# A change to a kernel

A Trainium2 kernel in raw Bass. Each change is traced through the code before it is run; then its result is given, and at the end why.

## The inputs

From the reference program:

~~~python
D_MODEL = 1024
BATCH = 1
SEQ = 256
DEPTH = 2
CHUNK = 64
Q_BLOCK = 128
N_MIXERS = 2
EPS = 1e-6
MLA_HEADS = 16
MLA_NOPE = 64
MLA_ROPE = 32
MLA_V = 64
MLA_Q_LORA = 384
MLA_KV_LORA = 256
MLA_IN = MLA_Q_LORA + MLA_KV_LORA + MLA_ROPE
ROPE_THETA = 10000.0
SSM_EXPAND = 2
D_INNER = SSM_EXPAND * D_MODEL
SSM_HEADDIM = 64
SSM_HEADS = D_INNER // SSM_HEADDIM
SSM_GROUPS = 4
SSM_HPG = SSM_HEADS // SSM_GROUPS
SSM_STATE = 128
SSM_CONV = 4
SSM_CHUNK = CHUNK
CONV_DIM = D_INNER + 2 * SSM_GROUPS * SSM_STATE
SSM_IN = D_INNER + CONV_DIM + SSM_HEADS
D_FF = 2816
N_EXPERTS = 8
TOP_K = 2
D_EXPERT = 2816
HEAD_DIM = 64
NSA_HEADS = 8
NSA_KV_GROUPS = 2
NSA_REP = NSA_HEADS // NSA_KV_GROUPS
CMP_LEN = 32
CMP_STRIDE = 16
CMP_HIDDEN = 128
SEL_BLOCK = 64
SEL_TOPK = 16
WINDOW = 512
MOBA_HEADS = 8
MOBA_BLOCK = 256
MOBA_TOPK = 3
NEG = -1e30
TINY = 1e-30
FORCE_BONUS = 1e4
NSA_WIDTH = NSA_HEADS * HEAD_DIM
NSA_KV_WIDTH = NSA_KV_GROUPS * HEAD_DIM
_drawn_inputs = setup_inputs
def setup_inputs(seed=0):
    out = dict(first_inputs(seed))
    for name, value in second_inputs(seed + 1).items():
        if name != "x":
            out[name + "_2"] = value
    return out
def setup_inputs(seed=0):
    import zlib
    import numpy as np
    out = dict(_drawn_inputs(seed))
    spreads = {}
    factors = {'mla_q_norm': 7.102,
     'ssm_conv_b': 4.017,
     'ssm_d': 2.676,
     'ffn1_norm_2': 8.0,
     'mix_norm_2': 8.0,
     'cmpk_pos_2': 8.0,
     'ffn2_norm_2': 8.0,
     'final_norm_2': 31.664,
     'cmpv_pos_2': 8.0}
    for name, (base, spread) in spreads.items():
        noise = np.random.default_rng([zlib.crc32(name.encode()), seed]).standard_normal(out[name].shape)
        drawn = base * np.exp(spread * noise) if base else spread * noise
        out[name] = __import__('jax').numpy.asarray(drawn.astype(out[name].dtype))
    for name, factor in factors.items():
        out[name] = (out[name] * factor).astype(out[name].dtype)
    return out
~~~

## The kernel

This version passes the check below. Parts that the changes do not touch are left out, as marked.

~~~python
import math
from contextlib import ExitStack
import numpy as np
import concourse.bass as bass
from concourse import mybir
F32 = mybir.dt.float32
F32R = mybir.dt.float32r
I32 = mybir.dt.int32
U32 = mybir.dt.uint32
ALU = mybir.AluOpType
ACT = mybir.ActivationFunctionType
AX = mybir.AxisListType
P = 128
S = 256
# ... lines 15 to 34 left out
def const_array():
# ... lines 36 to 53 left out
    co, si = tables(np.arange(S))
# ... lines 55 to 57 left out
    m = np.zeros((S, 16), np.float32)
    m[:, :NCMP] = end[None, :] <= np.arange(S)[:, None]
# ... lines 60 to 122 left out
        self.free = ()
def build(nc, A, out):
    with ExitStack() as ctx:
# ... lines 126 to 131 left out
        sizes = [("cst", cw), ("raw", NRAW * SLOTW), ("parts", NSPLIT * 2 * SLOTW), ("X", 2 * D), ("xn", 2 * D),
                 ("hTh", 8 * S), ("hTl", 8 * S), ("mod", 3 * D), ("grow", 2 * D), ("arena", ARENA), ("small", 1728),
# ... lines 134 to 148 left out
        hTh = view("hTh", "hTh", 8 * S, F32R).rearrange("p (k t) -> p k t", k=8)
        hTl = view("hTl", "hTl", 8 * S, F32R).rearrange("p (k t) -> p k t", k=8)
        hT = (hTh, hTl)
        hTf = view("hTf", "hTh", 8 * S)
# ... lines 153 to 155 left out
        AR = view("arena", "arena", ARENA)
        ARR = view("arenar", "arena", ARENA, F32R)
        sm = view("small", "small", 1728)
# ... lines 159 to 170 left out
        def walk(plans):
            PE, V, A_, SP, GP = (Queue(q, c) for q, c in zip(q_sem, (False, True, True, False, False)))
# ... lines 173 to 185 left out
            def small(w):
                a = smat[0]
                smat[0] += w
                assert smat[0] <= 1728
                return sm[:, a:a + w]
            class Item:
                pass
            class Stream:
# ... lines 194 to 198 left out
                def issue(self, n):
# ... lines 200 to 205 left out
                    dst = it.raw.rearrange("p (a b) -> p a b", a=shape[0]) if len(shape) == 2 else it.raw
                    SP.dma(lambda e, d=dst, s=src: e.dma_start(d, s), self.sems[n % k], *waits)
                    it.tok = (self.sems[n % k], 16 * (n // k + 1))
                    it.shape, it.split, it.w, it.dst, it.cut = shape, split, w, dst, False
                    self.items.append(it)
                    self.raw_free.append(None)
                def cut(self, n):
# ... lines 213 to 222 left out
                    ta = A_.op(lambda e: e.activation(hi, it.raw, ACT.Copy), it.tok,
                               *([self.part_free[m - k]] if m >= k else []), chain=False)
                    tv = V.op(lambda e: e.tensor_tensor(lo, it.raw, hi.bitcast(F32), ALU.subtract), ta, chain=False)
                    it.part = m
                    self.part_free.append(None)
                    self.raw_free[n] = tv
                    it.tok = tv
# ... lines 230 to 255 left out
                def load(self, src, shape, split):
                    n = len(self.seen)
                    self.seen.append((src, shape, split))
                    if self.plan is None:
                        it = Item()
                        z = self.raw[:, 0, 0:int(np.prod(shape))]
                        it.dst = z.rearrange("p (a b) -> p a b", a=shape[0]) if len(shape) == 2 else z
                        it.h = it.l = it.dst
# ... lines 264 to 302 left out
            def load_small(dst, src, *after):
                GP.dma(lambda e, d=dst, s=src: e.dma_start(d, s), s_small, *after)
                n_small[0] += 16
                return (s_small, n_small[0])
            def bcast(row, n):
                return row.rearrange("(a n) -> a n", a=1).to_broadcast([P, n])
# ... lines 309 to 311 left out
            condT = small(8)
# ... lines 313 to 315 left out
            for n, w in (("ada_b", 96), ("conv_w", 96), ("conv_b", 24), ("router", 64), ("cpos", 64)):
                gw[n] = small(w)
                t_sm = load_small(gw[n], A[n])
            for n in ("dt_bias", "a_log", "dskip"):
                gw[n] = small(32)
# ... lines 321 to 326 left out
            def tt_op(o, a, b, op, *after):
                return V.op(lambda e: e.tensor_tensor(o, a, b, op), *after)
            def ts_op(o, a, s1, s2, op0, op1, *after):
                if op1 is None:
                    return V.op(lambda e: e.tensor_scalar(o, a, s1, None, op0), *after)
                return V.op(lambda e: e.tensor_scalar(o, a, s1, s2, op0, op1), *after)
            def stt(o, a, s, b, op0, op1, *after):
                return V.op(lambda e: e.scalar_tensor_tensor(out=o, in0=a, scalar=s, in1=b, op0=op0, op1=op1), *after)
            def act(o, a, f, *after, **kw):
                return A_.op(lambda e: e.activation(o, a, f, **kw), *after)
            def vcopy(o, a, *after):
                return V.op(lambda e: e.tensor_copy(o, a), *after)
            ssq = small(8)
            msq = small(8)
            rst = small(8)
            nwt = small(8)
            warm = small(1)
            vv(lambda e: e.memset(warm, 1.0))
            A_.op(lambda e: e.activation(warm, warm, ACT.Copy), V.last())
            def rsqrt_of(m, r, u, t):
# ... lines 347 to 350 left out
                ts_op(u, u, -0.5, 1.5, ALU.mult, ALU.add)
                return tt_op(r, r, u, ALU.mult)
            def rsqrt(w, n, *after):
                t = ts_op(msq[:, 0:w], ssq[:, 0:w], 1.0 / n, EPS, ALU.mult, ALU.add, *after)
# ... lines 355 to 367 left out
            def split_out(h, l, psum, tok, *after):
                ta = act(h, psum, ACT.Copy, tok, *after)
                return tt_op(l, psum, h.bitcast(F32), ALU.subtract, ta)
            def to_T_part(src, dst, tt, k0, n, b, *after):
                t = transposes([src[:, tt, (k0 + j) * P:(k0 + j + 1) * P] for j in range(n)], b, *after)
                o = [d[:, k0:k0 + n, tt * P:(tt + 1) * P] for d in dst]
# ... lines 374 to 378 left out
            def to_T(src, dst, ktiles, *after):
                for tt in range(2):
                    ready = [after[tt]] if len(after) == 2 else after
                    for k0 in range(0, ktiles, 4):
                        tok = to_T_part(src, dst, tt, k0, min(4, ktiles - k0), next_bank(0, 8), *ready)
# ... lines 384 to 386 left out
            def rms(g, tg, gi, shift=None, to=None):
# ... lines 388 to 397 left out
                for tt in range(2):
                    r = rst[:, tt:tt + 1]
                    t = ts_op(msq[:, tt:tt + 1], ssq[:, 2 * tt:2 * tt + 1], ssq[:, 2 * tt + 1:2 * tt + 2], EPS,
                              ALU.add, ALU.add, sq[tt])
                    rsqrt_of(msq[:, tt:tt + 1], r, nwt[:, tt:tt + 1], t)
                    t = stt(to[:, tt, :], X[:, tt, :], r, g, ALU.mult, ALU.mult, tg, xn_read[0])
# ... lines 404 to 472 left out
            def ffn(wg, wu, wd, ready, evac, gate=None, nxt=None):
                hid = [ARR[:, i * 5632:(i + 1) * 5632].rearrange("p (f t) -> p f t", f=22) for i in range(2)]
                tmp = AR[:, 11264:12288].rearrange("p (f t) -> p f t", f=4)
# ... lines 476 to 478 left out
                def up(j):
                    bs = [banks[(2 * j + f) % 4] for f in range(2)]
                    for w, o in ((wg, 0), (wu, S)):
                        for k0 in (0, 4):
                            it = load(wview(w)[:, k0:k0 + 4, j * 256:j * 256 + 256], (4, 256))
                            def mm(e, it=it, o=o, k0=k0):
                                for f in range(2):
                                    for k in range(4):
                                        ws = tuple(x[:, k, f * P:(f + 1) * P] for x in (it.h, it.l))
                                        m = mm3(e, bs[f].t[:, o:o + S], ws, tuple(h[:, k0 + k, :] for h in hT),
# ... lines 489 to 494 left out
                    for f in range(2):
                        ft = 2 * j + f
                        b = bs[f]
                        ta = act(tmp[:, ft % 4, :], b.t[:, 0:S], ACT.Silu, t, *([hid_tok[ft - 4]] if ft >= 4 else []))
                        tv = tt_op(hf[:, ft % 4, :], tmp[:, ft % 4, :], b.t[:, S:2 * S], ALU.mult, ta)
                        b.free = (tv,)
                        ta = act(hid[0][:, ft, :], hf[:, ft % 4, :], ACT.Copy, tv)
                        hid_tok[ft] = tt_op(hid[1][:, ft, :], hf[:, ft % 4, :], hid[0][:, ft, :].bitcast(F32),
                                            ALU.subtract, ta)
# ... lines 504 to 544 left out
            def add_half(tt, h, b, t):
                x = X[:, tt, h * 512:(h + 1) * 512]
                return stt(x, b.t[:, :], 0.5, x, ALU.mult, ALU.add, t)
# ... lines 548 to 553 left out
            acols = small(96)
# ... lines 555 to 559 left out
            def ada_sum(it, n, k0):
                a = acc_ada[n % 2]
                for k in range(2):
                    s_ = condT[:, k0 + k:k0 + k + 1]
                    if k0 + k == 0:
                        t = ts_op(a, it.dst[:, k, :], s_, None, ALU.mult, None, it.tok, t_cond,
                                  *([col_mm[n - 2]] if n >= 2 else []))
                    else:
                        t = stt(a, it.dst[:, k, :], s_, a, ALU.mult, ALU.add, it.tok)
# ... lines 569 to 599 left out
            def mod_rows(i, half, parts):
                if 1 in parts:
                    g, tg, gi = load_row(bcast(A["norm_g"][i, half], D))
                for a in parts:
                    for h in range(2):
                        b = rows_bank()
                        o = 24 * (2 * i + half) + 8 * a + 4 * h
                        def mm(e, b=b, o=o):
                            for j in range(4):
                                m = e.matmul(b.t[:, j * P:(j + 1) * P], acols[:, o + j:o + j + 1].to_broadcast([P, P]),
# ... lines 610 to 613 left out
                        if a == 1:
                            t = stt(d, b.t[:, :], 1.0, g[:, h * 512:(h + 1) * 512], ALU.add, ALU.mult, t, tg)
# ... lines 616 to 629 left out
            def attention(jobs, mask, scale, W, ready, hooks={}):
# ... lines 631 to 635 left out
                def stage1(i):
                    q, k, v, o, g, add = jobs[i]
                    b = banks[i % 3]
                    def mm(e):
                        e.matmul(b.t[:, 0:P], q[:, 0:P], k[:, 0:P], start=True, stop=True, skip_group_check=True)
                        return e.matmul(b.t[:, P:384], q[:, P:S], k, start=True, stop=True, skip_group_check=True)
# ... lines 642 to 644 left out
                    tv = stt(s, b.t[:, 0:384], scale, mask, ALU.mult, ALU.add, t, *w)
                    b.free = (tv,)
# ... lines 647 to 652 left out
                    act(s[:, 0:P], s[:, 0:P], ACT.Exp, tm, *wr, bias=m[:, 0:1], accum_out=r[:, 0:1])
                    t_e[i] = act(s[:, P:384], s[:, P:384], ACT.Exp, bias=m[:, 1:2], accum_out=r[:, 1:2])
# ... lines 655 to 667 left out
                def stage3(i):
# ... lines 669 to 678 left out
                    for qt in range(2):
                        if add:
                            t = stt(o(qt), b.t[:, qt * 64:qt * 64 + 64], r2[:, qt:qt + 1], o(qt), ALU.mult, ALU.add, t_o[i])
                        else:
                            t = ts_op(o(qt), b.t[:, qt * 64:qt * 64 + 64], r2[:, qt:qt + 1], None, ALU.mult, None, t_o[i])
# ... lines 684 to 700 left out
            small_attn = (small(6), small(6), small(6))
            def mla():
                R = carve(q=3072, kv=4096, qT=4096, kT=4096, proj=1344, cn=1280, cT=1280)
# ... lines 704 to 707 left out
                proj = R["proj"].rearrange("p (t n) -> p t n", t=2)
# ... lines 709 to 712 left out
                posf, ang, kk, r0 = small(2), small(32), small(32), small(32)
                cs = [small(32), small(32)]
                vcopy(posf, posi[:, 0:2], t_small)
                for tt in range(2):
                    ts_op(ang[:, tt * 16:tt * 16 + 16], C["invf"], posf[:, tt:tt + 1], None, ALU.mult, None, t_in)
                MAGIC = float(1.5 * 2 ** 23)
                for shift, quarter, o in ((math.pi / 2, 0.25, cs[0]), (0.0, 0.0, cs[1])):
                    ts_op(kk, ang, 1.0 / (2 * math.pi), quarter, ALU.mult, ALU.add)
                    ts_op(kk, kk, MAGIC, None, ALU.add, None)
                    ts_op(kk, kk, MAGIC, None, ALU.subtract, None)
                    prev = ang
                    left = 2 * math.pi
                    for bits in (5, 13, 21, 29):
                        cpart = math.floor(left * 2 ** bits) / 2 ** bits
                        left -= cpart
                        stt(r0, kk, -cpart, prev, ALU.mult, ALU.add, A_.last())
                        prev = r0
                    ts_op(r0, r0, shift, 3.1415925, ALU.add, ALU.min)
                    t = ts_op(r0, r0, -3.1415925, None, ALU.max, None)
# ... lines 732 to 736 left out
                def ev(tt, c, n, b, t):
                    b.free = (act(proj[:, tt, c:c + n], b.t[:, 0:n], ACT.Copy, t),)
# ... lines 739 to 741 left out
                for (a, b_) in ((0, 384), (384, 640)):
                    for tt in range(2):
                        t = act(cn[:, tt, a:b_], proj[:, tt, a:b_], ACT.Square, tp, V.last(), accum_out=ssq[:, tt:tt + 1])
                    rsqrt(2, b_ - a, t)
                    for tt in range(2):
                        t = stt(cn[:, tt, a:b_], proj[:, tt, a:b_], rst[:, tt:tt + 1], qn[:, a:b_], ALU.mult, ALU.mult, tq)
# ... lines 748 to 750 left out
                tmp = krtmp
                vv(lambda e: e.memset(krt, 0.0))
                for tt in range(2):
                    a1, a2 = proj[:, tt, 640:656], proj[:, tt, 656:672]
                    rope_pair(a1, a2, cos[:, tt, :], sin[:, tt, :], kr[:, tt, 64:80], kr[:, tt, 80:96], tmp[:, 0:16], t_cs)
# ... lines 756 to 764 left out
                for tt in range(2):
                    qv = q[:, tt, :].rearrange("p (h d) -> p h d", h=16)
                    x1, x2 = qv[:, :, 64:80], qv[:, :, 80:96]
                    co = cos[:, tt, :].unsqueeze(1).to_broadcast([P, 16, 16])
                    si = sin[:, tt, :].unsqueeze(1).to_broadcast([P, 16, 16])
# ... lines 770 to 773 left out
                    tt_op(x1, u[0], u[1], ALU.subtract)
# ... lines 775 to 777 left out
                for h in range(0, 16, 2):
                    b = next_bank(0, 8)
                    t = transposes([q[:, tt, (h + j) * 96:(h + j + 1) * 96] for j in range(2) for tt in range(2)], b, tq)
                    ta = act(qT[0:96, h:h + 2, :], b.t[0:96, :].rearrange("p (h t) -> p h t", h=2), ACT.Copy, t)
                    b.free = (ta,)
                    b = next_bank(0, 8)
                    t = transposes([kv[:, tt, (h + j) * P:(h + j) * P + 64] for j in range(2) for tt in range(2)], b, tq)
                    tv = vcopy(kT[0:64, h:h + 2, :], b.t[0:64, :].rearrange("p (h t) -> p h t", h=2), t)
                    b.free = (tv,)
                b = next_bank(0, 8)
                t = transposes([kr[:, tt, :] for tt in range(2)], b, tkr)
                tv = vv(lambda e: e.tensor_copy(kT[64:96, :, :],
                                                b.t[64:96, 0:S].unsqueeze(1).to_broadcast([32, 16, S])), t)
                b.free = (tv,)
# ... lines 792 to 796 left out
                t = attention(jobs, C["chunk"], float(96) ** -0.5, W, [ta, tv])
# ... lines 798 to 808 left out
            def rope_pair(x1, x2, co, si, o1, o2, tmp, *after):
                tt_op(o1, x1, co, ALU.mult, *after)
                tt_op(tmp, x2, si, ALU.mult)
                tt_op(o1, o1, tmp, ALU.subtract)
                tt_op(o2, x1, si, ALU.mult)
                tt_op(tmp, x2, co, ALU.mult)
                return tt_op(o2, o2, tmp, ALU.add)
            krt = small(192)
            krtmp = small(16)
            def mamba():
                R = carve(zs=4096, xb=6144, xtm=4096, xdt=4096, L=1024, M=1024)
# ... lines 820 to 823 left out
                Lb, Mb = R["L"], R["M"]
                ub = [Lb[:, 0:259], Lb[:, 259:518]]
                yb = [modf[:, 0:256], modf[:, 256:512]]
                GT = hTf
# ... lines 828 to 835 left out
                for j in range(12):
                    bs = [next_bank(0, 8) for _ in range(2)]
                    for k0 in (0, 4):
                        it = load(wview(w_in)[:, k0:k0 + 4, 2048 + j * 256:2048 + j * 256 + 256], (4, 256))
                        def mm(e, bs=bs, it=it, k0=k0):
                            for f in range(2):
                                for k in range(4):
                                    ws = tuple(x[:, k, f * P:(f + 1) * P] for x in (it.h, it.l))
                                    m = mm3(e, bs[f].t[:, 0:S], ws, tuple(h[:, k0 + k, :] for h in hT),
# ... lines 845 to 851 left out
                    for f in range(2):
# ... lines 853 to 855 left out
                        ta = act(u[:, 3:259], b.t[:, 0:S], ACT.Copy, t, t_pad, *([t_u[ct - 2]] if ct >= 2 else []))
                        b.free = (ta,)
                        ts_op(y, u[:, 3:259], cwv[:, ct, 3:4], gw["conv_b"][:, ct:ct + 1], ALU.mult, ALU.add, ta,
                              *([t_s[ct - 2]] if ct >= 2 else []))
                        for k in range(2, -1, -1):
                            tv = stt(y, u[:, k:k + S], cwv[:, ct, k:k + 1], y, ALU.mult, ALU.add)
                        t_u[ct] = tv
                        if ct >= 1:
                            c1 = ct - 1
                            t_s[c1] = act(xb[:, c1, :], yb[c1 % 2], ACT.Silu, t_u[c1])
                t_s[23] = act(xb[:, 23, :], yb[1], ACT.Silu, t_u[23])
                t_xb = t_s[23]
                def evz(tt, c, n, b, t):
                    b.free = (act(zs[:, tt, c:c + n], b.t[:, 0:n], ACT.Silu, t),)
                gemm_tm(hT_lhs, 8, w_in, 0, 2048, th, evz)
                t_z = A_.last()
                dt, dA, acs, e1, e0 = small(64), small(64), small(64), small(32), small(32)
                s1, s2, s3 = small(64), small(64), small(64)
                def ev_dt(tt, c, n, b, t):
                    b.free = (tt_op(dt[:, tt * 32:(tt + 1) * 32], b.t[:, 0:32], gw["dt_bias"], ALU.add, t),)
                gemm_tm(hT_lhs, 8, w_in, 5120, 5152, th, ev_dt)
                flush((1, 1, 2))
                ts_op(s1, dt, -1.0, None, ALU.mult, None)
                t = tt_op(s1, s1, dt, ALU.min)
                ta = act(s1, s1, ACT.Exp, t)
                ts_op(s2, s1, 2.0, None, ALU.add, None, ta)
                vv(lambda e: e.reciprocal(s2, s2))
                tt_op(s1, s1, s2, ALU.mult)
                tt_op(s2, s1, s1, ALU.mult)
                vv(lambda e: e.memset(s3, 2.0 / 21.0))
                for k in range(9, -1, -1):
                    tt_op(s3, s3, s2, ALU.mult)
                    ts_op(s3, s3, 2.0 / (2 * k + 1), None, ALU.add, None)
                tt_op(s3, s3, s1, ALU.mult)
                stt(dt, dt, 0.0, s3, ALU.max, ALU.add)
                ta = act(gw["a_log"], gw["a_log"], ACT.Exp, t_small)
                for tt in range(2):
                    t_dA = stt(dA[:, tt * 32:(tt + 1) * 32], dt[:, tt * 32:(tt + 1) * 32], -1.0, gw["a_log"],
                               ALU.mult, ALU.mult, ta)
                b = next_bank(0, 8)
                def mm(e, b=b):
                    e.matmul(b.t[:, 0:64], C["triu"], dA, start=True, stop=True, skip_group_check=True)
# ... lines 898 to 903 stand in the diff
                t_e = act(e1, acs[:, 32:64], ACT.Exp)
                for tt in range(2):
                    for c0 in range(0, 16, 4):
                        b = next_bank(0, 8)
                        t = transposes([xb[:, c0 + j, tt * P:(tt + 1) * P] for j in range(4)], b, t_xb)
                        ta = act(xtm[:, tt, c0 * P:c0 * P + 512], b.t[:, :], ACT.Copy, t)
                        b.free = (ta,)
                def hv(a):
                    return a.rearrange("p (h d) -> p h d", d=64)
                def hb(a, n=32):
                    return a.unsqueeze(2).to_broadcast([P, n, 64])
                for tt in range(2):
                    tt_op(hv(xdt[:, tt, :]), hv(xtm[:, tt, :]), hb(dt[:, tt * 32:(tt + 1) * 32]), ALU.mult, ta)
                t_x = tt_op(hv(xw0), hv(xdt[:, 0, :]), hb(e0), ALU.mult, t_e, t_xb)
                t_G = []
                for g in range(4):
                    b = next_bank(0, 8)
                    def mm(e, g=g, b=b):
                        for j, (s_, t_) in enumerate(((0, 0), (1, 1), (0, 1))):
                            m = e.matmul(b.t[:, j * P:(j + 1) * P], xb[:, 16 + g, s_ * P:(s_ + 1) * P],
                                         xb[:, 20 + g, t_ * P:(t_ + 1) * P], start=True, stop=True, skip_group_check=True)
                        return m
                    t = PE.op(mm, t_xb, *b.free)
                    tt_op(GT[:, g * 384:g * 384 + 256].rearrange("p (a t) -> p a t", a=2),
                          b.t[:, 0:256].rearrange("p (a t) -> p a t", a=2),
                          C["triu"].unsqueeze(1).to_broadcast([P, 2, P]), ALU.mult, t)
                    t = vcopy(GT[:, g * 384 + 256:g * 384 + 384], b.t[:, 256:384])
                    b.free = (t,)
                    t_G.append(t)
                yT = [ARR[:, a:a + 4096].rearrange("p (k t) -> p k t", k=16) for a in (4096, 14336)]
                t_mm = {}
                ybank = {}
                units = [(tt, g, hh) for tt in range(2) for g in range(4) for hh in range(2)]
                t_M = {}
                t_L = {}
                def decay(u):
                    tt, g, hh = units[u]
                    b = banks[u % 2]
                    def mm(e):
                        for j in range(4):
                            h = tt * 32 + g * 8 + hh * 4 + j
                            m = e.matmul(b.t[:, j * P:(j + 1) * P], dA[:, h:h + 1].to_broadcast([P, P]), C["triu"],
                                         start=True, stop=True, skip_group_check=True)
                        return m
                    t = PE.op(mm, t_dA, *b.free)
                    L = Lb[:, (u % 2) * 512:(u % 2) * 512 + 512]
# ... lines 950 to 962 stand in the diff
                        ybank[(tt, g)] = banks[2 + (u // 2) % 2]
                    b = ybank[(tt, g)]
                    M = Mb[:, (u % 2) * 512:(u % 2) * 512 + 512]
                    def mm(e):
                        for j in range(4):
                            c = (hh * 4 + j) * 64
                            m = e.matmul(b.t[:, c:c + 64], M[:, j * P:(j + 1) * P],
                                         xdt[:, tt, g * 512 + c:g * 512 + c + 64], start=True, stop=True,
                                         skip_group_check=True)
                        return m
                    t_mm[u] = PE.op(mm, t_M[u], t_x, *b.free)
                    if hh == 0:
                        return
                    gs = slice(g * 512, (g + 1) * 512)
                    x8 = hv(xtm[:, tt, gs])
                    tt_op(x8, x8, hb(gw["dskip"][:, g * 8:g * 8 + 8], 8), ALU.mult, t_small)
                    t = tt_op(xtm[:, tt, gs], xtm[:, tt, gs], b.t[:, :], ALU.add, t_mm[u])
                    b.free = (t,)
                    if tt == 1:
                        bo = banks[4 + g % 2]
                        to = PE.op(lambda e: e.matmul(bo.t[:, :], GT[:, g * 384 + 256:g * 384 + 384], xw0[:, gs],
                                                      start=True, stop=True), t_x, *t_G, *bo.free)
                        t = tt_op(hv(xdt[:, 1, gs]), hv(bo.t[:, :]), hb(e1[:, g * 8:g * 8 + 8], 8), ALU.mult, to, t_e)
                        bo.free = (t,)
                        tt_op(xtm[:, tt, gs], xtm[:, tt, gs], xdt[:, 1, gs], ALU.add)
                    t = tt_op(xtm[:, tt, gs], xtm[:, tt, gs], zs[:, tt, gs], ALU.mult, t_z)
                    act(xdt[:, tt, gs], xtm[:, tt, gs], ACT.Square, t, accum_out=yss[:, tt * 4 + g:tt * 4 + g + 1])
                yss = ssq
                for u in range(len(units) + 1):
                    if u < len(units):
                        decay(u)
                    if u >= 1:
                        apply(u - 1)
                rsqrt(8, 512, A_.last())
                for tt in range(2):
                    for hf in range(2):
                        nrow, tn, ni = load_row(bcast(A["ssm_norm"][0, hf * D:(hf + 1) * D], D))
                        for gg in range(2):
                            g = 2 * hf + gg
                            gs = slice(g * 512, (g + 1) * 512)
                            t = stt(xtm[:, tt, gs], xtm[:, tt, gs], rst[:, tt * 4 + g:tt * 4 + g + 1],
# ... lines 1004 to 1015 left out
            def moe():
                R = carve(acc=2048, xc=4096, hc=1024, hcT=3072, ysb=1024, tmp=1024, Pm=512, Pg=512, PgT=512)
# ... lines 1018 to 1020 left out
                lg, mask, gate, pos = small(16), small(16), small(16), small(16)
                top, idf, w12, m1 = small(16), small(16), small(8), small(8)
                ta = act(rparts[:, 0:64], gw["router"], ACT.Copy, t_small)
                t_rp = tt_op(rparts[:, 64:128], gw["router"], rparts[:, 0:64].bitcast(F32), ALU.subtract, ta)
# ... lines 1025 to 1034 left out
                for tt in range(2):
# ... lines 1036 to 1041 left out
                    t = tt_op(wv[:, 1:2], t8[:, 1:2], t8[:, 0:1], ALU.subtract)
                    ta = act(wv[:, 1:2], wv[:, 1:2], ACT.Exp, t)
                    ts_op(wv[:, 0:1], wv[:, 1:2], 1.0, None, ALU.add, None, ta)
# ... lines 1045 to 1047 left out
                    ts_op(m1, C["iota8"], idf[:, tt * 8:tt * 8 + 1], None, ALU.is_equal, None)
                    ts_op(k8, C["iota8"], idf[:, tt * 8 + 1:tt * 8 + 2], None, ALU.is_equal, None)
                    ts_op(g8, k8, wv[:, 1:2], None, ALU.mult, None)
                    stt(g8, m1, wv[:, 0:1], g8, ALU.mult, ALU.add)
# ... lines 1052 to 1063 left out
                ts_op(m1[:, 0:1], m1[:, 0:1], float(P) + 0.5, None, ALU.is_gt, None)
# ... lines 1065 to 1087 left out
            def expert_pass(R, acc, ps, mask, gate, pos):
# ... lines 1089 to 1094 left out
                tmp = R["tmp"].rearrange("p (b n) -> p b n", b=2)
# ... lines 1096 to 1107 left out
                def one_hot(e):
                    s = e % 2
                    for tt in range(2):
                        c = tt * 8 + e
                        ts_op(Pm[:, s, tt, :], C["iota"][:, ps * P:(ps + 1) * P], pos[:, c:c + 1], mask[:, c:c + 1],
                              ALU.is_equal, ALU.mult, *([t_gm[e - 2], t_gt[e - 2]] if e >= 2 else []))
                        t_oh[e] = ts_op(Pg[:, s, tt, :], Pm[:, s, tt, :], gate[:, c:c + 1], None, ALU.mult, None)
                def gather(e):
# ... lines 1116 to 1127 left out
                    def gates():
                        t_gt[e] = transposes([Pg[:, s, 0, :], Pg[:, s, 1, :]], bT, t_oh[e])
                        t_pg[e] = act(PgT[:, s, :], bT.t[:, 0:S], ACT.Copy, t_gt[e], *([t_sc[e - 2]] if e >= 2 else []))
# ... lines 1131 to 1143 left out
                def up(e, j):
# ... lines 1145 to 1160 left out
                    tb = tmp[:, i % 2, 0:n]
                    ta = act(tb, bg.t[:, 0:n], ACT.Silu, t, *([t_h[i - 2]] if i >= 2 else []))
                    bg.free = (ta,)
                    t_h[i] = tt_op(hc[:, i % 2, 0:n], tb, bu.t[:, 0:n], ALU.mult, ta, *([t_hT[i - 2]] if i >= 2 else []))
# ... lines 1165 to 1172 left out
                def down(i):
# ... lines 1174 to 1187 left out
                    if j == 5:
                        for h in range(2):
                            ta = act(ysb[:, h * 512:(h + 1) * 512], by[h].t[:, :], ACT.Copy, t,
                                     *([t_sc[e - 1]] if e else []))
                            by[h].free = (ta,)
                        t_y[e] = ta
# ... lines 1194 to 1213 left out
            def mixer2(l):
                R = carve(z=2 * ZW, qaT=1024, qbT=1024, kbT=1024, ksT=512, kwT=512, fl=480, cmp=256, O=2048,
                          W=2304, tmp=1024, pc=256)
# ... lines 1217 to 1219 left out
                th = to_T(xn, hT, 8, *rms(g, tg, gi))
                cosd = C["cosd"].rearrange("p (t n) -> p t n", t=2)
                sind = C["sind"].rearrange("p (t n) -> p t n", t=2)
                gs = small_gs
                gsv = gs.rearrange("p (t h b) -> p t h b", t=2, b=3)
                u8 = R["tmp"][:, 0:512]
                zt = {}
                tk = {}
                def ev(tt, c, n, b, t):
                    if c >= 2840:
                        t = act(z[:, tt, c:c + n], b.t[:, 0:n], ACT.Sigmoid, t)
                    elif tt == 0:
                        t = act(z[:, tt, c:c + n], b.t[:, 0:n], ACT.Copy, t)
                    else:
                        t = vcopy(z[:, tt, c:c + n], b.t[:, 0:n], t)
                    zt[c, tt] = t
                    b.free = (t,)
                def proj(a, b_):
                    gemm_tm(hT_lhs, 8, A["w_in_2"][l], a, b_, th, ev)
                def add_v(f, *a):
                    fills.append(("v", lambda: f(*a)))
                def add_p(f, *a):
                    fills.append(("p", lambda b: f(b, *a)))
                def rope(name, c, nh, tt, chunk):
                    x = z[:, tt, c:c + nh * 64].rearrange("p (h d) -> p h d", h=nh)
                    u = u8[:, 0:nh * 64].rearrange("p (h d) -> p h d", h=nh)
                    for a, o in ((0, 32), (32, 0)):
                        tt_op(u[:, :, a:a + 32], x[:, :, o:o + 32],
                              sind[:, tt, a:a + 32].unsqueeze(1).to_broadcast([P, nh, 32]), ALU.mult, zt[chunk, tt])
                    tt_op(x, x, cosd[:, tt, :].unsqueeze(1).to_broadcast([P, nh, 64]), ALU.mult)
                    tk[name] = tt_op(x, x, u, ALU.add)
                def heads_T(b, name, c, dst, j0):
                    d = dst.rearrange("p (a t) -> p a t", t=S)
                    tp = transposes([z[:, tt, c + (j0 + j) * P:c + (j0 + j + 1) * P] for j in range(2) for tt in range(2)],
# ... lines 1254 to 1269 stand in the diff
                kcT = R["cmp"][:, 0:32]
                vcb = R["cmp"][:, 32:160]
                hid = R["cmp"][:, 160:190]
                kcb = u8[:, 0:128]
                ktm = u8[:, 128:256]
                cfl = R["fl"].rearrange("p (k g c) -> p k g c", k=16, g=2)
                cflat = R["fl"].rearrange("p (k n) -> p k n", k=16)
                names = (("cmpk_w1_2", "cmpk_w2_2"), ("cmpv_w1_2", "cmpv_w2_2"))
                def cmp_blocks(b, a):
                    c = 536 + 128 * a
                    tp = transposes([z[:, tt, c:c + P] for tt in range(2)], b, zt[512, 0], zt[512, 1])
                    bv = b.t[:, 0:S]
                    for l2 in range(2):
                        for g_ in range(2):
                            src = bass_strided(bv[g_ * 64:(g_ + 1) * 64, :], l2)
                            tv = tt_op(cfl[l2 * 64:(l2 + 1) * 64, :, g_, :], src,
                                       cp[l2 * 64:(l2 + 1) * 64, l, a, :].unsqueeze(2).to_broadcast([64, 16, NCMP]),
                                       ALU.add, tp, t_small, *([tk["w1"]] if a else []))
                    tk["fl"] = tv
                    b.free = (tv,)
                def cmp_w1(b, a):
                    its = [load(wview(A[names[a][0]][l])[:, k:k + 8, :], (8, 128), split=False) for k in (0, 8)]
                    def mm(e):
                        for k in range(16):
                            m = e.matmul(b.t[:, 0:2 * NCMP], its[k // 8].dst[:, k % 8, :], cflat[:, k, :],
                                         start=(k == 0), stop=(k == 15))
                        return m
                    t = tk["w1"] = PE.op(mm, *[it.tok for it in its], tk["fl"], *b.free)
                    for it in its:
                        done(it, t)
                    tk["hid"] = act(hid, b.t[:, 0:2 * NCMP], ACT.Gelu_apprx_tanh, t, *([tk["w2"]] if a else []))
                    b.free = (tk["hid"],)
                def cmp_w2(b, a):
                    w2t = load(A[names[a][1]][l], (64,), split=False)
                    def mm(e):
                        for g_ in range(2):
                            m = e.matmul(b.t[0:NCMP, g_ * 64:(g_ + 1) * 64], hid[:, g_ * NCMP:(g_ + 1) * NCMP],
                                         w2t.dst, start=True, stop=True, skip_group_check=True)
                        return m
                    t = tk["w2"] = PE.op(mm, w2t.tok, tk["hid"], *b.free)
                    done(w2t, t)
                    if a == 1:
                        tk["vc"] = vcopy(vcb[0:NCMP, :], b.t[0:NCMP, 0:128], t)
                        b.free = (tk["vc"],)
# ... lines 1314 to 1318 left out
                    for a_, o in ((0, 32), (32, 0)):
                        tt_op(u[:, :, a_:a_ + 32], x[:, :, o:o + 32],
                              C["csin"][0:NCMP, a_:a_ + 32].unsqueeze(1).to_broadcast([NCMP, 2, 32]), ALU.mult)
                    tt_op(x, x, C["ccos"][0:NCMP, :].unsqueeze(1).to_broadcast([NCMP, 2, 64]), ALU.mult)
                    tt_op(x, x, u, ALU.add)
                    kd = R["pc"].rearrange("p (g r n) -> p g r n", g=2, r=2)
                    for r in range(2):
                        tk["kd"] = vcopy(kd[0:NCMP, :, r, :], x)
                def cmp_kT(b):
# ... lines 1328 to 1332 left out
                    t = PE.op(mm, tk["kd"], *b.free)
                    kv_ = kcT.rearrange("p (g c) -> p g c", g=2)
                    tk["kc"] = vcopy(kv_[:, :, 0:NCMP], b.t[:, 0:32].rearrange("p (g c) -> p g c", g=2)[:, :, 0:NCMP], t)
                    b.free = (tk["kc"],)
                def half(ap, h):
                    return ap[(h % 2) * 64:(h % 2) * 64 + 64, :]
                qa = R["qaT"].rearrange("p (a t) -> p a t", t=S)
                qb = R["qbT"].rearrange("p (a t) -> p a t", t=S)
                kb = R["kbT"].rearrange("p (a t) -> p a t", t=S)
                ks = R["ksT"].rearrange("p (a t) -> p a t", t=S)
                kw = R["kwT"].rearrange("p (a t) -> p a t", t=S)
# ... lines 1344 to 1349 left out
                PcT = [R["tmp"][:, 0:512], R["tmp"][:, 512:1024]]
                def gates():
                    tk["gs"] = act(gs.rearrange("p (t n) -> p t n", t=2), z[:, :, 512:536], ACT.Sigmoid,
                                   zt[512, 0], zt[512, 1])
                def cmp_scores(b, r):
                    def mm(e):
                        for a in range(4):
                            h = 2 * a + r
                            for qt in range(2):
                                c = (a * 2 + qt) * 16
                                m = e.matmul(b.t[:, c:c + NCMP], half(qa[:, h // 2, :], h)[:, qt * P:(qt + 1) * P],
                                             half(kcT, h)[:, (h // 4) * 16:(h // 4) * 16 + NCMP], start=True, stop=True,
                                             skip_group_check=True)
                        return m
                    t = PE.op(mm, tk["kc"], tk["qaT"], *b.free)
                    bv = b.t[:, 0:128].rearrange("p (a t c) -> p a t c", a=4, t=2)
                    for qt in range(2):
                        t = stt(Pr[:, :, r, qt, 0:NCMP], bv[:, :, qt, 0:NCMP], 0.125,
                                cadd[:, qt, 0:NCMP].unsqueeze(1).to_broadcast([P, 4, NCMP]), ALU.mult, ALU.add, t)
                    b.free = (t,)
                def cmp_exp():
                    vv(lambda e: e.tensor_reduce(cmx, Pn, AX.X, ALU.max))
                    t = tt_op(Pn, Pn, cmx.unsqueeze(2).to_broadcast([P, 16, NCMP]), ALU.subtract)
                    tk["exp"] = act(Pn, Pn, ACT.Exp, t)
                def cmp_sum():
                    for qt in range(2):
                        tt_op(Pc[:, :, qt, 0:NCMP], Pc[:, :, qt, 0:NCMP],
                              cmul[:, qt, 0:NCMP].unsqueeze(1).to_broadcast([P, 8, NCMP]), ALU.mult, tk["exp"])
                    vv(lambda e: e.tensor_reduce(cmx, Pn, AX.X, ALU.add))
                    ts_op(cmx, cmx, TINY, None, ALU.max, None)
                    vv(lambda e: e.reciprocal(cmx, cmx))
                    cmv = cmx.rearrange("p (h t) -> p h t", t=2)
                    tt_op(cmv, cmv, gsv[:, :, :, 0].rearrange("p t h -> p h t"), ALU.mult, tk["gs"])
                    tk["pc"] = tt_op(Pn, Pn, cmx.unsqueeze(2).to_broadcast([P, 16, NCMP]), ALU.mult)
                def cmp_PT(b, i):
                    tp = transposes([Pn[:, 4 * i + j, :] for j in range(4)], b, tk["pc"])
                    tk["PT", i] = act(PcT[i % 2][0:NCMP, :], b.t[0:NCMP, :], ACT.Copy, tp,
                                      *([tk["PV", i - 2]] if i >= 2 else []))
                    b.free = (tk["PT", i],)
                def cmp_PV(b, i):
                    def mm(e):
                        for j in range(4):
                            g_ = (2 * i + j // 2) // 4
                            m = e.matmul(b.t[:, j * 64:(j + 1) * 64], PcT[i % 2][0:NCMP, j * P:(j + 1) * P],
                                         vcb[0:NCMP, g_ * 64:g_ * 64 + 64], start=True, stop=True, skip_group_check=True)
                        return m
                    t = tk["PV", i] = PE.op(mm, tk["PT", i], tk["vc"], *b.free)
# ... lines 1397 to 1434 stand in the diff
                def O_(c):
                    return lambda qt: O[:, qt, c:c + 64]
                def v_(c):
                    return lambda kt: z[:, kt, c:c + 64]
                jobs = []
                for k_, c, br in ((ks, 920, 1), (kw, 1176, 2)):
                    for h in range(8):
                        g_ = h // 4
                        jobs.append((half(qa[:, h // 2, :], h), half(k_[:, g_, :], h), v_(c + g_ * 64), O_(h * 64),
                                     gsv[:, :, h, br], True))
                for h in range(8):
                    jobs.append((half(qb[:, h // 2, :], h), half(kb[:, h // 2, :], h), v_(2328 + h * 64), O_(512 + h * 64),
                                 None, False))
                hooks = {18: lambda b, at: to_T_part(O, hT, 0, 0, 4, b, at[15]),
                         19: lambda b, at: tk.update(O0=to_T_part(O, hT, 1, 0, 4, b, at[15]))}
                t_att = attention(jobs, C["causal"], 0.125, R["W"],
                                  [tk[n] for n in ("qaT", "qbT", "kbT", "ksT", "kwT", "gs")]
                                  + [zt[c, tt] for c in (512, 1024, 2328) for tt in range(2)], hooks)
                def part(b, name, src, tt, k0, tok):
                    tk[name, tt] = to_T_part(src, hT, tt, k0, 4, b, tok)
                def ev_a(tt, c, n, b, t):
                    b.free = (tt_op(xn[:, tt, c:c + n], b.t[:, 0:n], z[:, tt, 2840 + c:2840 + c + n], ALU.mult, t,
                                    zt[2840 + c, tt]),)
                def ev_b(tt, c, n, b, t):
                    u = R["tmp"][:, 0:n]
                    t = tt_op(u, b.t[:, 0:n], z[:, tt, 3864 + c:3864 + c + n], ALU.mult, t, zt[3864 + c, tt])
                    b.free = (t,)
                    t = tt_op(xn[:, tt, c:c + n], xn[:, tt, c:c + n], u, ALU.add)
                    add_p(part, "m%d" % c, xn, tt, c // P, t)
                def ev_o(tt, c, n, b, t):
                    x = X[:, tt, c:c + n]
                    X_tok[tt, c // 512] = tt_op(x, x, b.t[:, 0:n], ALU.add, t)
                    b.free = (X_tok[tt, c // 512],)
                for tt in range(2):
                    add_p(part, "O", O, tt, 4, t_att)
                gemm_tm(hT_lhs, 4, A["w_branch_nsa_2"][l], 0, D, [tk["O0"]], ev_a)
                gemm_tm(parts_lhs(hT, 4), 4, A["w_branch_moba_2"][l], 0, D, lambda k: [tk["O", 0], tk["O", 1]], ev_b)
                gemm_tm(hT_lhs, 8, A["w_out_2"][l], 0, D,
                        lambda k: [tk["m%d" % c, tt] for c in ((0,) if k <= 4 else (0, 512)) for tt in range(2)],
# ... lines 1474 to 1476 left out
            small_gs = small(48)
            small_cm = small(16)
# ... lines 1479 to 1571 left out
~~~

## The check

Each version is built for the chip and then run in the instruction-level simulator with its race detector on. The run must end, and the outputs must be finite and agree with the reference within bounds. A version can fail by a data race, a semaphore race, a deadlock, NaN or inf, wrong values, a read of memory that it has not written, or a refusal by the build. The simulator fills memory that was never written with NaN and refuses most reads of bytes that still belong to an earlier tile.

## Change 1, to the kernel above

~~~diff
--- before.py
+++ after.py
@@ -898,6 +898,8 @@
                     return e.matmul(b.t[:, 64:96], C["ones"], dA[:, 0:32], start=True, stop=True, skip_group_check=True)
                 t = PE.op(mm, t_dA, *b.free)
                 vcopy(acs, b.t[:, 0:64], t)
+                nacs = small(64)
+                t_na = ts_op(nacs, acs, -1.0, None, ALU.mult, None)
                 tv = tt_op(e0, b.t[:, 64:96], acs[:, 0:32], ALU.subtract)
                 b.free = (tv,)
                 act(e0, e0, ACT.Exp, tv)
@@ -950,13 +952,12 @@
                     M = Mb[:, (u % 2) * 512:(u % 2) * 512 + 512]
                     for j in range(4):
                         h = tt * 32 + g * 8 + hh * 4 + j
-                        tv = ts_op(L[:, j * P:(j + 1) * P], b.t[:, j * P:(j + 1) * P], acs[:, h:h + 1], 0.0,
-                                   ALU.subtract, ALU.min, t)
-                    b.free = (tv,)
-                    ta = act(L, L, ACT.Exp, tv)
-                    t_M[u] = tt_op(M.rearrange("p (a t) -> p a t", a=4), L.rearrange("p (a t) -> p a t", a=4),
-                                   GT[:, g * 384 + tt * P:g * 384 + (tt + 1) * P].unsqueeze(1).to_broadcast([P, 4, P]),
-                                   ALU.mult, ta, *([t_mm[u - 2]] if u >= 2 else []))
+                        ta = act(L[:, j * P:(j + 1) * P], b.t[:, j * P:(j + 1) * P], ACT.Exp, t, t_na,
+                                 *([t_M[u - 2]] if u >= 2 else []), bias=nacs[:, h:h + 1])
+                    b.free = (ta,)
+                    t_M[u] = stt(M.rearrange("p (a t) -> p a t", a=4), L.rearrange("p (a t) -> p a t", a=4), 1.0,
+                                 GT[:, g * 384 + tt * P:g * 384 + (tt + 1) * P].unsqueeze(1).to_broadcast([P, 4, P]),
+                                 ALU.min, ALU.mult, ta, *([t_mm[u - 2]] if u >= 2 else []))
                 def apply(u):
                     tt, g, hh = units[u]
                     if hh == 0:
@@ -1254,16 +1255,18 @@
                                     b, tk[name])
                     tk[name + "T"] = act(d[:, j0:j0 + 2, :], b.t[:, :].rearrange("p (a t) -> p a t", a=2), ACT.Copy, tp)
                     b.free = (tk[name + "T"],)
-                def group_T(b, name, c, dst):
-                    d = dst.rearrange("p (a t) -> p a t", t=S)
-                    w = R["tmp"][:, 512:1024]
-                    u = w.rearrange("p (t g r n) -> p t g r n", t=2, g=2, r=2)
+                def group_copy(c):
+                    u = R["tmp"][:, 512:1024].rearrange("p (t g r n) -> p t g r n", t=2, g=2, r=2)
                     for tt in range(2):
                         for r in range(2):
                             t = vcopy(u[:, tt, :, r, :], z[:, tt, c:c + P].rearrange("p (g n) -> p g n", g=2),
                                       *([tk["group"]] if "group" in tk else []))
+                    tk["copy"] = t
+                def group_T(b, name, dst):
+                    d = dst.rearrange("p (a t) -> p a t", t=S)
+                    w = R["tmp"][:, 512:1024]
                     tk["group"] = transposes([w[:, tt * 256 + g_ * P:tt * 256 + (g_ + 1) * P] for g_ in range(2)
-                                              for tt in range(2)], b, t)
+                                              for tt in range(2)], b, tk["copy"])
                     tk[name + "T"] = act(d, b.t[:, :].rearrange("p (a t) -> p a t", a=2), ACT.Copy, tk["group"])
                     b.free = (tk[name + "T"],)
                 cp = gw["cpos"].rearrange("p (l a k) -> p l a k", l=2, a=2)
@@ -1397,38 +1400,55 @@
                     t = vcopy(O[:, :, i * 128:(i + 1) * 128].rearrange("p t (h d) -> p t h d", h=2),
                               b.t[:, 0:256].rearrange("p (h t d) -> p t h d", h=2, t=2), t)
                     b.free = (t,)
+                def nop():
+                    pass
                 dense[0] = True
                 proj(512, 1024)
+                add_p(cmp_blocks, 0)
                 add_v(gates)
-                for a in range(2):
-                    add_p(cmp_blocks, a)
-                    add_p(cmp_w1, a)
-                    add_p(cmp_w2, a)
-                    if a == 0:
-                        add_p(cmp_kT)
+                add_p(cmp_w1, 0)
+                add_p(cmp_blocks, 1)
                 proj(1024, 1304)
-                for tt in range(2):
-                    add_v(rope, "ks", 792, 2, tt, 512)
-                for tt in range(2):
-                    add_v(rope, "kw", 1048, 2, tt, 1024)
-                add_p(group_T, "ks", 792, R["ksT"])
-                add_p(group_T, "kw", 1048, R["kwT"])
-                for name, c, dst in (("qa", 0, R["qaT"]), ("qb", 1304, R["qbT"]), ("kb", 1816, R["kbT"])):
-                    proj(c, c + 512)
-                    for tt in range(2):
-                        add_v(rope, name, c, 8, tt, c)
-                    for j0 in (0, 2):
-                        add_p(heads_T, name, c, dst, j0)
-                for r in range(2):
-                    add_p(cmp_scores, r)
+                add_v(rope, "ks", 792, 2, 0, 512)
+                add_p(cmp_w2, 0)
+                add_v(rope, "ks", 792, 2, 1, 512)
+                add_p(cmp_w1, 1)
+                add_v(rope, "kw", 1048, 2, 0, 1024)
+                proj(0, 512)
+                add_p(cmp_kT)
+                add_v(rope, "kw", 1048, 2, 1, 1024)
+                add_p(cmp_w2, 1)
+                add_v(rope, "qa", 0, 8, 0, 0)
+                add_v(rope, "qa", 0, 8, 1, 0)
+                proj(1304, 1816)
+                add_v(group_copy, 792)
+                add_v(rope, "qb", 1304, 8, 0, 1304)
+                add_p(group_T, "ks", R["ksT"])
+                add_v(rope, "qb", 1304, 8, 1, 1304)
+                add_v(group_copy, 1048)
+                proj(1816, 2328)
+                add_p(heads_T, "qa", 0, R["qaT"], 0)
+                add_p(group_T, "kw", R["kwT"])
+                add_p(heads_T, "qa", 0, R["qaT"], 2)
+                add_v(rope, "kb", 1816, 8, 0, 1816)
+                add_v(rope, "kb", 1816, 8, 1, 1816)
+                proj(2328, 2840)
+                add_p(heads_T, "qb", 1304, R["qbT"], 0)
+                add_p(heads_T, "qb", 1304, R["qbT"], 2)
+                add_p(cmp_scores, 0)
+                add_p(cmp_scores, 1)
+                add_p(heads_T, "kb", 1816, R["kbT"], 0)
                 add_v(cmp_exp)
+                add_p(heads_T, "kb", 1816, R["kbT"], 2)
+                add_v(nop)
                 add_v(cmp_sum)
+                add_v(nop)
+                add_v(nop)
                 for i in range(5):
                     if i < 4:
                         add_p(cmp_PT, i)
                     if i:
                         add_p(cmp_PV, i - 1)
-                proj(2328, 2840)
                 proj(2840, ZW)
                 while fills:
                     fill_item()
~~~

### Trace

1. Hunks in order.
- After `vcopy(acs, ...)`: new `nacs = small(64)` and a VectorE negation with token `t_na`. Touches the `small` buffer (limit 1728).
- `decay`: four VectorE subtract/min ops and one ScalarE Exp become four ScalarE Exps reading bank `banks[u % 2]` with `bias=nacs[:, h:h+1]`, then a `stt` (min 1.0, mult GT). Touches the `L` and `M` halves, `b.free` and `t_M`.
- `group_T` is split into `group_copy(c)` (VectorE into `tmp[512:1024]`) and `group_T(b, name, dst)`, joined by `tk["copy"]`.
- The `mixer2` schedule: fill order, the fills' place among the projections, and `nop` fills. Touches `z`, `tmp`, `fl`, `cmp`, `pc` and the `tk` tokens.

2. Does `nacs` fit? In float columns, printed allocations come to: condT 8, five weights 344, three rows 96, ssq to warm 33, acols 96, attention 18, mla 2+96+64=162, krt and krtmp 208, mamba 256+192=448, moe 64+48=112, gs and cm 64. The sum is 1589. Adding 64 gives 1653, leaving 75 columns for allocations in left-out lines. Those lines (313-315, 321-326, 555-559 among others) are not printed, so the total cannot be formed. No printed line exceeds 1728; a residual risk stays.

3. Who writes `nacs` before its reads? `ts_op(nacs, acs, -1.0, ...)` follows `vcopy(acs, ...)` on the VectorE queue. The Trainium skill (VectorE page) warns that same-engine read-after-write needs a semaphore. The queue is built with flag True, and the passing calls opt out by `chain=False`, so this default call is chained; the original `tt_op(e0, ..., acs)` depends on the same ordering. ScalarE waits `t_na` explicitly. The bank is released with the later `tv`. Closed.

4. `decay` arithmetic at u=0 (tt=0, g=0, hh=0). h runs 0..3; bias is -acs[s,h] and the PSUM value is the cumulative sum at t, so ScalarE forms exp(acs[t]-acs[s]). Middle u=9: tt=1, g=0, hh=1, h=36..39. Last u=15: tt=1, g=3, hh=1, h=32+24+4+j=60..63, inside 64 columns. For t>=s the exponent is at most rounding above zero, and min with 1.0 gives what exp(min(x,0)) gave.

5. Can masked elements go wrong? For t<s the exponent is positive, up to the decay summed over 127 steps; above about 88, fp32 Exp gives inf. The `stt` applies min first: min(inf,1)=1, then times GT. GT was multiplied by `C["triu"]`, so the product is 1*0=0, never inf*0. M is finite. Whether inf is actually reached depends on `dt` and `a_log` draws that are left out, and whether an inf in L alone would be reported is not shown. The data path to the outputs stays finite; this is the main numerical risk.

6. Are the `L` halves ordered? u=2 writes half 0 again by ScalarE; its reader was the VectorE `stt` of u=0, and the code passes `t_M[u - 2]`. At u=0 and u=1, `Lb` last served as conv `ub`; its last VectorE readers precede `t_na` in the chained queue, and the wait on `t_na` covers them. The M overwrite waits `t_mm[u - 2]`. Closed.

7. Bank release: `b.free = (ta,)` names the fourth Exp. The Trainium skill states the ScalarE queue is strict FIFO, and these calls keep the default chain, so the four reads end by then. PE for u=2 waits `*b.free`. VectorE no longer reads that bank. Closed. A ScalarE PSUM read with a [P,1] SBUF bias is legal; the `stt` has an immediate scalar and two SBUF tensors at partition 0.

8. Compression order, taking the list front to back as the token use requires: blocks0, gates, w1(0), blocks1, rope ks0, w2(0), rope ks1, w1(1), rope kw0, kT, rope kw1, w2(1). Could blocks1 overwrite `fl` early? It waits `tk["w1"]`, already set by w1(0). w1(0) took `tk["fl"]` before blocks1 replaced it. w1(1) overwrites `hid` and waits `tk["w2"]`, set by w2(0). kT needs `tk["kd"]` from w2(0). Every key exists.

9. New overlap: rope ks0 uses `u8[:, 0:128]` just before w2(0) uses `kcb` in the same bytes. Is the writer of `kcb` ordered after the rope's reads? The copy is in left-out lines 1314-1318. The following `tt_op(u[:, :, a_:a_ + 32], x..., ...)` carries no token, so it is likely ordered behind a VectorE producer. That likely puts ropes and `kcb` on one chained queue. The printed lines therefore show no race.

10. Ropes against projections: qa is queued after `proj(0, 512)`, qb after 1304, kb after 1816, ks after 512, kw after 1024. Each `zt[chunk, tt]` key has been written by `ev`. `heads_T` for each name follows both its ropes, and `tk[name]` holds the later VectorE token.

11. `group_copy(792)` follows both ks ropes. `group_T("ks")` waits `tk["copy"]`. `group_copy(1048)` comes later with `"group" in tk`, so it waits the first transposes before overwriting `tmp[512:1024]`; `group_T("kw")` then takes the new token. No second copy slips between a copy and its transpose. Closed.

12. `PcT` aliases `tmp`. PT(0) writes `tmp[0:512]` after `tk["pc"]`, which is behind every rope on VectorE. PT(1) writes `tmp[512:1024]` by ScalarE, after the kw evacuation on that queue, which had waited for the transposes. PT(2) and PT(3) wait `PV` of i-2, issued in the loop before them (i=2 adds PT(2) after PV(0) was added at i=1). Closed.

13. `pc` holds `kd`. Scores wait `tk["kc"]`, which follows the PE read of `kd`, and the VectorE write waits those scores. `tk["qaT"]` is set before `cmp_scores`, and `vc` before PV. `nop` takes no argument and suits `add_v`. `while fills` drains the rest before attention, whose listed tokens are all set. The pacing inside the gemm and the weight-stream slots are left out.

14. Weighing: no certain fault follows. The riskiest new access is the unclamped Exp into `L`, made harmless to the result by `ALU.min, ALU.mult`. Behind it come the 64 extra columns against 1728, and the ScalarE overwrite of `L`, closed by `t_M[u - 2]`. The forecast is a pass, with an intermediate inf as the leading alternative.

Verdict before the run: it passes the check (chance of passing: 70 in 100).

### Result

The version produced NaN or inf.

~~~text
NonfiniteError: dt.float32@pb1_set+128:[[512, 128], [1, 128]]_acted has 56 nonfinite elements, 0.341796875%
~~~

## Trying a fix

Step 5 names this fault. Of the 128 by 128 elements acted on, 56 (0.341796875%) are nonfinite; `pb1_set+128` matches slice j=1 of an odd unit, likely `banks[1]`. The later `ALU.min` comes too late, so the clamp must precede Exp; Relu keeps it on ScalarE.

~~~diff
--- before.py
+++ after.py
@@ -898,7 +898,5 @@
                     return e.matmul(b.t[:, 64:96], C["ones"], dA[:, 0:32], start=True, stop=True, skip_group_check=True)
                 t = PE.op(mm, t_dA, *b.free)
-                vcopy(acs, b.t[:, 0:64], t)
-                nacs = small(64)
-                t_na = ts_op(nacs, acs, -1.0, None, ALU.mult, None)
+                t_na = vcopy(acs, b.t[:, 0:64], t)
                 tv = tt_op(e0, b.t[:, 64:96], acs[:, 0:32], ALU.subtract)
                 b.free = (tv,)
@@ -953,7 +951,8 @@
                     for j in range(4):
                         h = tt * 32 + g * 8 + hh * 4 + j
-                        ta = act(L[:, j * P:(j + 1) * P], b.t[:, j * P:(j + 1) * P], ACT.Exp, t, t_na,
-                                 *([t_M[u - 2]] if u >= 2 else []), bias=nacs[:, h:h + 1])
+                        ta = act(L[:, j * P:(j + 1) * P], b.t[:, j * P:(j + 1) * P], ACT.Relu, t, t_na,
+                                 *([t_M[u - 2]] if u >= 2 else []), bias=acs[:, h:h + 1], scale=-1.0)
                     b.free = (ta,)
+                    ta = act(L, L, ACT.Exp, scale=-1.0)
                     t_M[u] = stt(M.rearrange("p (a t) -> p a t", a=4), L.rearrange("p (a t) -> p a t", a=4), 1.0,
                                  GT[:, g * 384 + tt * P:g * 384 + (tt + 1) * P].unsqueeze(1).to_broadcast([P, 4, P]),
~~~

Relu stores max(acs[s]-acs[t], 0), and Exp with scale -1.0 then sees only values at or below zero, so it stays within 1. The in-place Exp follows the four Relus on the chained ScalarE queue, and the `stt` waits for it. The positive bias removes `nacs` and its 64 columns. The remaining risks are whether the build and simulator take Relu with a negative scale and a bias column, and a hidden fault in the `mixer2` order. Chance of passing: 82 in 100.

The patched version passed the check.

The run confirms that with every exponent at or below zero the check passes, `mixer2` order included; it was not run on a chip. The patch cures the overflow and adds no order beyond what is needed. It gives up the `nacs` negation and adds an Exp pass over `L` on ScalarE, while the trailing `ALU.min` with 1.0 now has little left to clamp. That `pb1` is `banks[1]` rests on left-out naming, as "likely" says. That the in-place Exp waits for the four Relus rests on the default chain of `Queue`, whose code is left out.

## Why change 1 failed

The check lists NaN or inf as a failure of its own, and the run shows that an intermediate value counts. Before the change, `ALU.subtract, ALU.min` with 0.0 came ahead of the Exp and kept every masked exponent at or below zero.

A chip would likely be unharmed: min(inf, 1.0) is 1, and GT is 0 there through `C["triu"]`. The Trainium skill (ScalarE page) gives Exp of +Inf as +Inf, not NaN; that a large finite exponent, as here, also gives no NaN is inferred.

The trace in hindsight. Step 5 found the arithmetic and then set it aside: "whether an inf in L alone would be reported is not shown". Step 14 repeated the error by resting on "made harmless to the result", which answers whether the values are wrong, not whether an inf arises.

Step 5 also leaned on unknown draws of `dt` and `a_log`. The exact magnitude is not printed, but the code before the change clamped at 0.0 ahead of the Exp, and nothing printed keeps a sum of up to 127 terms below 88. That should have made NaN or inf the leading forecast.

Step 4's claim that min with 1.0 gives what exp(min(x,0)) gave is made for t>=s and after the min; it does not speak of what the Exp writes for t<s. Of the deciding steps, 6 and 7 hold: the patched version still relies on the wait on `t_M[u - 2]` and on the ScalarE order.

To carry over. When a clamp moves from before an Exp to after it, bound the exponent over the masked elements too; where the check rejects inf on the way, a later min and a zero mask do not save the version.
